# A change to a kernel

A Trainium2 kernel in Tile. Each change is traced through the code before it is run; then its result is given, and at the end why.

## The inputs

From the reference program:

~~~python
D_MODEL = 1024
BATCH = 1
SEQ = 1024
DEPTH = 1
DEC_BATCH = 8
DEC_SEQ = 8
PAST_LEN = 8192
PAGE_SIZE = 128
N_MIXERS = 4
G = D_MODEL // N_MIXERS
N_BLOCKS = 10
D_IN = N_BLOCKS * G
SC_WIDTH = 3
POOL_WINDOWS = (2, 4, 8, 16)
N_POOL = len(POOL_WINDOWS)
POOL_CH = G // N_POOL
POOL_BUF = max(POOL_WINDOWS) - 1
HGRN_HEADS = 4
HGRN_DK = G // HGRN_HEADS
HGRN_DV = G // HGRN_HEADS
HGRN_CHUNK = 64
CONF_WIDTH = 31
D_FF = -(-8 * D_MODEL // (3 * 256)) * 256
EPS = 1e-6
F_MIN = 1e-20
kernel_name = 'hybrid_shortconv_pool_hgrn2_conformer_step'
_drawn_inputs = setup_inputs
def setup_inputs(seed: int = 0) -> dict:
    key = jax.random.key(seed)
    ks = jax.random.split(key, 32)
    def nrm(k, shape, s):
        return jax.random.normal(k, shape, jnp.float32) * s
    def gain(k, shape):
        return 1.0 + 0.05 * jax.random.normal(k, shape, jnp.float32)
    return {
        'x_prompt': nrm(ks[0], (BATCH, SEQ, D_MODEL), 1.0),
        'x_sample': nrm(ks[1], (DEC_BATCH, DEC_SEQ, D_MODEL), 1.0),
        'state_conv': nrm(ks[2], (DEC_BATCH, DEPTH, SC_WIDTH - 1, G), 1.0),
        'state_pool': nrm(ks[3], (DEC_BATCH, DEPTH, POOL_BUF, G), 1.0),
        'state_hgrn': nrm(ks[4], (DEC_BATCH, DEPTH, HGRN_HEADS, HGRN_DK, HGRN_DV), 0.5),
        'state_conf': nrm(ks[5], (DEC_BATCH, DEPTH, CONF_WIDTH - 1, G), 0.5),
        'norm_mix_pre': gain(ks[6], (DEPTH, D_MODEL)),
        'norm_mix_post': gain(ks[7], (DEPTH, D_MODEL)),
        'w_in': nrm(ks[8], (DEPTH, D_MODEL, D_IN), D_MODEL ** -0.5),
        'conv_w': nrm(ks[9], (DEPTH, SC_WIDTH, G), SC_WIDTH ** -0.5),
        'pool_w': nrm(ks[10], (DEPTH, N_POOL, POOL_CH, POOL_CH), POOL_CH ** -0.5),
        'pool_scale': gain(ks[11], (DEPTH, G)),
        'hgrn_lb': nrm(ks[12], (DEPTH, G), 0.5),
        'hgrn_norm': gain(ks[13], (DEPTH, G)),
        'conf_dw': nrm(ks[14], (DEPTH, CONF_WIDTH, G), CONF_WIDTH ** -0.5),
        'conf_b': nrm(ks[15], (DEPTH, G), 0.02),
        'conf_ln_g': gain(ks[16], (DEPTH, G)),
        'conf_ln_b': nrm(ks[17], (DEPTH, G), 0.02),
        'w_out': nrm(ks[18], (DEPTH, N_MIXERS * G, D_MODEL), (N_MIXERS * G) ** -0.5),
        'norm_ffn_pre': gain(ks[19], (DEPTH, D_MODEL)),
        'norm_ffn_post': gain(ks[20], (DEPTH, D_MODEL)),
        'w_gate': nrm(ks[21], (DEPTH, D_MODEL, D_FF), D_MODEL ** -0.5),
        'w_up': nrm(ks[22], (DEPTH, D_MODEL, D_FF), D_MODEL ** -0.5),
        'w_down': nrm(ks[23], (DEPTH, D_FF, D_MODEL), D_FF ** -0.5),
    }
def setup_inputs(seed=0):
    import zlib
    import numpy as np
    out = dict(_drawn_inputs(seed))
    spreads = {}
    factors = {'hgrn_norm': 3.449, 'conf_b': 4.77, 'conf_ln_g': 2.777, 'conf_ln_b': 8.0}
    for name, (base, spread) in spreads.items():
        noise = np.random.default_rng([zlib.crc32(name.encode()), seed]).standard_normal(out[name].shape)
        drawn = base * np.exp(spread * noise) if base else spread * noise
        out[name] = __import__('jax').numpy.asarray(drawn.astype(out[name].dtype))
    for name, factor in factors.items():
        out[name] = (out[name] * factor).astype(out[name].dtype)
    return out
~~~

## The kernel

This version passes the check below. Parts that the changes do not touch are left out, as marked.

~~~python
from contextlib import ExitStack
from itertools import islice
import numpy as np
import concourse.bass as bass
import concourse.tile as tile
from concourse import mybir
F32 = mybir.dt.float32
F32R = mybir.dt.float32r
I32 = mybir.dt.int32
U32 = mybir.dt.uint32
AF = mybir.ActivationFunctionType
ALU = mybir.AluOpType
AX = mybir.AxisListType
PSUM = bass.MemoryType.PSUM
P = 128
SEQ = 1024
NB, TB = 8, 8
NT = SEQ + NB * TB
D = 1024
KT = D // P
G = 256
NF = 22
EPS = 1e-6
F_MIN = 1e-20
CH = [(0, 256), (256, 384), (640, 448)]
NG = SEQ // P
# ... lines 27 to 34 stand in the diff
MAGIC = 0x5F3759DF
_PAR = [("g_mix", 8), ("g_mixpost", 8), ("g_ffn", 8), ("g_ffnpost", 8), ("conv_w", 6), ("pool_scale", 2),
        ("lb", 2), ("hnorm", 2), ("dw", 62), ("cb", 2), ("lng", 2), ("lnb", 2)]
PCOL, _o = {}, 0
for _n, _c in _PAR:
    PCOL[_n] = _o
    _o += _c
NPAR = _o
C_ID, C_HO, C_INV, C_SEL, C_IC, C_BM = 0, 128, 130, 132, 134, 166
NCON = 174
def body(ctx, tc, xn, xT, win, wout, wgu, wdn, par, con, msk, poolw, s_conv, s_pool, s_hgrn, s_conf,
         yT, o_conv_p, o_pool_p, o_hgrn_p, o_conf_p, o_conv_s, o_pool_s, o_hgrn_s, o_conf_s, x1d, hd, hx):
    nc = tc.nc
    V, S, PE, GP, SY = nc.vector, nc.scalar, nc.tensor, nc.gpsimd, nc.sync
    cnt = [0]
    def T(pool, shape, tag, dt=F32, bufs=None):
        cnt[0] += 1
        kw = {} if bufs is None else {"bufs": bufs}
        return pool.tile(shape, dt, tag=tag, name=f"{tag}_{cnt[0]}", **kw)
    def TT(out, a, b, op=ALU.mult, eng=None):
        (eng or V).tensor_tensor(out, a, b, op)
    def TS(out, a, s1, s2, op0=ALU.mult, op1=ALU.add, eng=None):
        (eng or V).tensor_scalar(out=out, in0=a, scalar1=s1, scalar2=s2, op0=op0, op1=op1)
    def STT(out, a, s, b, op0=ALU.mult, op1=ALU.add, eng=None):
        (eng or V).scalar_tensor_tensor(out=out, in0=a, scalar=s, in1=b, op0=op0, op1=op1)
    def f32(ap):
        return ap.bitcast(F32)
    ph1, ph12 = ExitStack(), ExitStack()
    const = ctx.enter_context(tc.tile_pool(name="const", bufs=1, side="right"))
    xp = ctx.enter_context(tc.tile_pool(name="xp", bufs=1, side="right"))
    wp = ctx.enter_context(tc.tile_pool(name="wp", bufs=4, reuse_waits="tile"))
    mp = ph1.enter_context(tc.tile_pool(name="mp", bufs=1))
    yp = ph1.enter_context(tc.tile_pool(name="yp", bufs=1))
    prm = T(const, [P, NPAR], "prm")
    SY.dma_start(prm, par)
    cst = T(const, [P, NCON], "cst")
    SY.dma_start(cst, con)
# ... lines 72 to 76 left out
    V.memset(ones, 1.0)
    XH = [T(xp, [P, NT], f"xh{k}", F32R) for k in range(KT)]
    XL = [T(xp, [P, NT], f"xl{k}", F32R) for k in range(KT)]
    def rsqrt_steps(src, shape, scale, tag):
# ... lines 81 to 88 left out
        for _ in range(3):
# ... lines 90 to 93 left out
            STT(y, a, 1.5, y, ALU.add, ALU.mult)
            yield y
    def rsqrt(*args):
        for y in rsqrt_steps(*args):
            pass
        return y
    def load_w(src, kt=4):
        raw = T(wp, [P, 4 * P], "raw").rearrange("p (k c) -> p k c", c=P)
        SY.dma_start(raw, src)
        return raw
    def split_w(raw, hl):
        S.copy(hl[:, 0], raw)
        TT(hl[:, 1], raw, f32(hl[:, 0]), ALU.subtract)
    def mm_part(ps, hls, k, c):
        hl, kk, (o, n) = hls[k // 4], k % 4, CH[c]
        for wi, X in ((0, XH), (0, XL), (1, XH)):
            PE.matmul(ps[c][:, :n], hl[:, wi, kk], X[k][:, o:o + n], start=k == 0 and wi == 0 and X is XH,
                      stop=k == KT - 1 and wi == 1)
    def mm_unit(ps, hls, korder):
        for k in korder:
            hl, kk = hls[k // 4], k % 4
            for wi, X in ((0, XH), (0, XL), (1, XH)):
                for c, (o, n) in enumerate(CH):
                    PE.matmul(ps[c][:, :n], hl[:, wi, kk], X[k][:, o:o + n], start=k == korder[0] and wi == 0 and X is XH, stop=k == korder[-1] and wi == 1)
    mmp = ph12.enter_context(tc.tile_pool(name="mm", bufs=6, space=PSUM))
    smp = ph12.enter_context(tc.tile_pool(name="sm", bufs=2, space=PSUM))
    def sm():
        return T(smp, [P, 512], "sm")
    def mm3():
        return [T(mmp, [P, 512], "mm") for _ in CH]
    def ht(n=NT):
        return T(mp, [P, 16 + SEQ + NB * 24], "h", bufs=6)[:, :n]
    def zt(shape=None):
        return T(mp, shape or [P, NT], "z", bufs=2)
    def ut(n):
        return T(mp, [P, n], "u", bufs=2)
    ys = [T(yp, [P, NT], f"y{k}") for k in range(KT)]
    e = T(const, [P, 2], "lbe")
    mx = T(const, [P, 2], "lbm")
    V.tensor_copy(mx, prm[:, PCOL["lb"]:PCOL["lb"] + 2])
    TT(e, prm[:, PCOL["lb"]:PCOL["lb"] + 2], mx, ALU.subtract)
    S.activation(e, e, AF.Exp)
    V.reciprocal(mx, e)
# ... lines 137 to 139 left out
    TT(low, e, e, ALU.subtract)
    TS(oml, low, -1.0, 1.0)
    def tiny_stats(tiles, o, gr, scale, tag, pool, rhs=None, w=1):
        st = T(pool, [P, 512], "sm")
        if gr[-1][1] < P:
            V.memset(st[:, :w * len(gr)], 1.0)
        for i, (go, gn) in enumerate(gr):
            for j, t in enumerate(tiles):
                PE.matmul(st[:gn, i * w:(i + 1) * w], t[:, go - o:go - o + gn], ones[:, :1] if rhs is None else rhs,
                          start=j == 0, stop=j == len(tiles) - 1, skip_group_check=True)
        return rsqrt(st[:, :w * len(gr)], [P, w * len(gr)], scale, tag)
    def bcast(ps, col, n, off=0):
        PE.transpose(ps[:, off:off + n], col[:n].to_broadcast([n, P]), ident[:n, :n])
    def groups_in(o, n):
        return [(go, gn) for go, gn in GRP if o <= go < o + n]
    wraw, wq = {}, {}
    def load_unit(n):
        wraw[n] = [load_w(win[n][:, h * 4:h * 4 + 4]) for h in range(2)]
    def prep_unit(n):
        if n not in wraw:
            load_unit(n)
        wq[n] = []
        for raw in wraw.pop(n):
            hl = T(wp, [P, 2, 4 * P], "wop", F32R).rearrange("p w (k c) -> p w k c", c=P)
            split_w(raw, hl)
            wq[n].append(hl)
    UNITS = (10, 8, 12, 18, 16, 13, 19, 11, 9, 17, 4, 2, 6, 0, 5, 3, 7, 1, 14, 15)
    U0, U1, U2 = UNITS[:3]
    xs = [ys[i][:, :D] for i in range(KT)] + [ht(D)]
    for c, (o, n) in enumerate(CH):
        for i, (go, gn) in enumerate(GRP):
            if o <= go < o + n:
                SY.dma_start(xs[i][:gn], xn[go:go + gn, :])
# ... lines 173 to 175 left out
    V.memset(sst[2], 1.0)
    def x_idx(c):
        o, n = CH[c]
        return [i for i, (go, gn) in enumerate(GRP) if o <= go < o + n]
    def x_sq(c):
        ss = sst[c]
        for a, i in enumerate(x_idx(c)):
            gn = GRP[i][1]
            junk = ht(D)
            S.activation(junk[:gn], xs[i][:gn], AF.Square, accum_out=ss[:gn, a:a + 1])
            yield ss
    def x_norm(c, ss):
# ... lines 188 to 190 left out
        for a, i in enumerate(idx):
            gn = GRP[i][1]
            TS(xs[i][:gn], xs[i][:gn], r[:gn, a:a + 1], 0.0, eng=GP if c and a % 2 else V)
            yield
    def x_split(c, k):
        o, n = CH[c]
        ps = T(mmp, [P, 512], "mm") if k % 2 and c < 2 else sm()
        for i in x_idx(c):
            go, gn = GRP[i]
            PE.transpose(ps[:, go - o:go - o + gn], xs[i][:gn, k * P:(k + 1) * P], ident[:gn, :gn])
        S.activation(XH[k][:, o:o + n], ps[:, :n], AF.Copy, scale=pc("g_mix", k))
        STT(XL[k][:, o:o + n], ps[:, :n], pc("g_mix", k), f32(XH[k][:, o:o + n]), ALU.mult, ALU.subtract)
    with tc.manual_schedule(engines={mybir.EngineType.Activation, mybir.EngineType.DVE, mybir.EngineType.PE}):
        sq = [x_sq(c) for c in range(3)]
        def steps(g, n):
            for _ in range(n):
                next(g, None)
        for ss in sq[0]:
            pass
        steps(x_norm(0, ss), 99)
        prep_unit(U0)
        next(sq[1])
        ss1 = next(sq[1])
        x_split(0, 0)
        x_split(0, 1)
        next(sq[1])
        n1 = x_norm(1, ss1)
        pu = {u: [T(mmp, [P, 512], "mm")] for u in (U0,)}
        for k in range(2, KT):
# ... lines 220 to 222 left out
            if k >= 5:
                ss2 = next(sq[2])
        steps(n1, 99)
        next(sq[2])
# ... lines 227 to 229 left out
        pu[U0].append(T(mmp, [P, 512], "mm"))
        pu[U1] = [T(mmp, [P, 512], "mm")]
        for k in range(KT):
# ... lines 233 to 241 left out
        for k in range(4, KT):
# ... lines 243 to 245 left out
        pu[U0].append(T(mmp, [P, 512], "mm"))
        pu[U1].append(T(mmp, [P, 512], "mm"))
        for k in range(KT):
# ... lines 249 to 254 left out
        pu[U1].append(T(mmp, [P, 512], "mm"))
        load_unit(U2)
        for k in range(KT):
# ... lines 258 to 261 left out
    first, crit, bulk, due = [], [], [], []
    state = {"budget": 0.0, "tiny": 0}
    def fill(work, blocked):
        for g in list(work):
# ... lines 266 to 275 left out
    def hook(budget):
        state["budget"] += budget
        for cost, fn in due:
            fn()
            state["budget"] -= cost
        due.clear()
        blocked = []
        while state["budget"] > 0:
            cost = fill(first + crit, blocked)
            if cost is None:
                cost = fill(bulk, blocked)
                if cost is None:
                    break
            elif cost < 0:
                state["tiny"] += 1
                if state["tiny"] % 3 == 0:
                    cost -= fill(bulk, blocked) or 0.0
            state["budget"] -= abs(cost)
        state["budget"] = min(state["budget"], 0.0)
# ... lines 295 to 298 left out
        for _ in range(10000):
# ... lines 300 to 304 left out
    def take(**want):
        while any(free[r] < n for r, n in want.items()):
            yield None
        give(**{r: -n for r, n in want.items()})
# ... lines 309 to 316 left out
    def run(gen):
        for _ in gen:
            pass
    done = set()
    def after(name):
        while name not in done:
            yield None
    def wait(n=1):
        for _ in range(n):
# ... lines 326 to 328 left out
        yield from take(sm=1)
# ... lines 330 to 337 left out
        held = True
# ... lines 339 to 363 left out
    def evac(ps, out, func=AF.Copy):
# ... lines 365 to 370 left out
        yield from take(z=1)
        sg[j] = zt()
        evac(ps, sg[j], AF.Sigmoid)
        give(mm=3)
    def d_val(j, ps):
        yield from take(u=1)
# ... lines 377 to 381 left out
        while j not in sg:
# ... lines 383 to 389 left out
        give(mm=3, z=1)
# ... lines 391 to 420 left out
        give(u=1)
# ... lines 422 to 427 left out
        yield from take(h=2)
# ... lines 429 to 446 left out
        give(h=2)
# ... lines 448 to 464 left out
        yield from take(z=1)
        zu[j] = zt()
        evac(ps, zu[j])
        give(mm=3)
    def a_c(j, ps):
        while j not in zu:
            yield from wait(LW)
        yield from take(u=1)
# ... lines 473 to 482 left out
        give(mm=3, z=1)
# ... lines 484 to 497 left out
        give(u=1)
# ... lines 499 to 504 left out
        give(mm=3)
# ... lines 506 to 508 left out
        yield from take(u=1)
# ... lines 510 to 517 left out
        give(mm=3)
# ... lines 519 to 521 left out
    def b_pool(j, p, s):
        yield from wait(2 * LW)
        yield from take(h=2)
# ... lines 525 to 528 left out
        tiles = [ht(BW) for _ in range(2)]
        for i in range(steps):
            nxt = tiles[i % 2]
            lo = 2 * sh - 1
# ... lines 533 to 546 left out
        give(u=1, h=1)
# ... lines 548 to 557 left out
        give(h=1)
# ... lines 559 to 561 left out
        yield from take(h=1)
        f = ht()
        evac(ps, f, AF.Sigmoid)
        give(mm=3)
        HF[j] = f
    def c_q(j, ps):
        yield from take(h=1)
        q = ht()
        evac(ps, q, AF.Silu)
        give(mm=3)
# ... lines 572 to 574 left out
        yield from take(z=1)
        z = zt()
        evac(ps, z)
        give(mm=3)
        yield from wait(2 * LW)
        yield from take(v=1)
# ... lines 581 to 593 left out
        give(z=1)
# ... lines 595 to 598 left out
        while j not in HF:
            yield None
        f, q = HF[j], HQ[j]
        yield from take(h=1)
        S.activation(f, f, AF.Identity, scale=oml[:, j:j + 1], bias=low[:, j:j + 1])
        kk = ht()
        S.activation(kk, f, AF.Identity, scale=-1.0, bias=ones[:, :1])
# ... lines 606 to 658 left out
        yield from take(h=1)
# ... lines 660 to 684 left out
        give(h=2)
# ... lines 686 to 754 left out
        yield from take(sm=1)
        ps = sm()
        k_token(0, ps[:, :P])
        kt = k_evac(0, ps[:, :P])
        give(sm=1)
# ... lines 760 to 827 left out
        give(h=1)
        yield from take(z=1)
# ... lines 830 to 844 left out
        give(z=1, h=1)
        done.add(("hgrn", j))
    def c_g(j, ps):
        yield from take(z=1)
        z = zt()
        evac(ps, z, AF.Silu)
        give(mm=3)
# ... lines 852 to 856 left out
        give(z=1)
# ... lines 858 to 863 left out
    def prep_steps(n):
        for raw in wraw.pop(n):
            hl = T(wp, [P, 2, 4 * P], "wop", F32R).rearrange("p w (k c) -> p w k c", c=P)
# ... lines 867 to 869 left out
    def unit(n, ps):
        order = korder if n == UNITS[-1] else range(KT)
        for k in order:
            hl, kk = wq[n][k // 4], k % 4
# ... lines 874 to 883 left out
    rawp = [(wp, 4)]
    def wop(pools):
        pool, bufs = pools[turns["wop"] % len(pools)]
        turns["wop"] += len(pools) > 1
        return T(pool, [P, 2, 4 * P], "wop", F32R, bufs=bufs)
    def raw2k():
        pool, bufs = rawp[turns["raw"] % len(rawp)]
        turns["raw"] += 1
        return T(pool, [P, 2 * PW if bufs == 3 else 4 * P], "raw", bufs=bufs)[:, :4 * P]
    def split2k(raw, hl):
        S.copy(hl[:, 0], raw)
        TT(hl[:, 1], raw, f32(hl[:, 0]), ALU.subtract)
    def out_steps(pools):
        n = len(WO)
        WO.append([wop(pools) for h in range(2)])
        raws = [raw2k() for h in range(2)]
        for h in range(2):
            SY.dma_start(raws[h].rearrange("p (k c) -> p k c", c=P), wout[n][:, h * 4:h * 4 + 4])
        for h in range(2):
            yield 0.6
            split2k(raws[h], WO[n][h])
    def prep_out(pools):
        for _ in out_steps(pools):
            pass
    def put_y():
        for i, k in enumerate(korder):
            while reached[0] <= i:
                yield None
            yield from after(("y", k))
            for o, n in ([(0, NT)] if k != korder[-1] else [(o, PW) for o in PIECES]):
                S.copy(XH[k][:, o:o + n], ys[k][:, o:o + n])
                if n == NT:
                    yield None
                TT(XL[k][:, o:o + n], ys[k][:, o:o + n], f32(XH[k][:, o:o + n]), ALU.subtract)
                yield n * 0.0011
    with tc.manual_schedule(engines={mybir.EngineType.PE, mybir.EngineType.DVE}):
        for i, n in enumerate(UNITS):
            handler, j = HANDLERS[n]
            nxt = UNITS[i + 1] if i + 1 < len(UNITS) else None
            if n in pu:
                first.append(handler(j, pu[n]))
# ... lines 925 to 930 left out
            if nxt is not None:
                load_unit(nxt)
                first.append(chain(wait(3), prep_steps(nxt)))
# ... lines 934 to 937 left out
            first.append(handler(j, ps))
        bulk.insert(0, chain(out_steps([(wp, 4)]), out_steps([(wp, 4)])))
        until(lambda: not first and not crit and not bulk)
    ph1.close()
    ph12.close()
    psp = ctx.enter_context(tc.tile_pool(name="psp", bufs=8, space=PSUM, reuse_waits="tile"))
    def bank():
        return T(psp, [P, 512], "p")
    phm, phw, ph3a = (ExitStack() for _ in range(3))
    px = ctx.enter_context(tc.tile_pool(name="px", bufs=9, side="right", reuse_waits="tile"))
    pm = phm.enter_context(tc.tile_pool(name="pm", bufs=1, side="right", reuse_waits="tile"))
    wqa = ctx.enter_context(tc.tile_pool(name="wqa", bufs=1, reuse_waits="tile"))
    wqb = phw.enter_context(tc.tile_pool(name="wqb", bufs=1, reuse_waits="tile"))
    WOPS = [(wqa, 6)] * 2 + [(wp, 4)] * 4 + [(wqa, 6)] * 4
    LAG = 2
    def stats(sq, n):
        gr = [min(a, n - P) for a in range(0, n, P)]
        st = bank()
        for i, a in enumerate(gr):
            PE.matmul(st[:, i:i + 1], sq[:, a:a + P], ones[:, :1], start=True, stop=True, skip_group_check=True)
        return st[:, :len(gr)], gr
    def spread(r, gr):
        ps = bank()
        for i, a in enumerate(gr):
# ... lines 962 to 969 left out
    def project(q):
        o = PIECES[q]
        m, acc = M[q], A[q]
        group = 3 if q == 0 else 1
        order = (5, 6, 7, 0, 1, 2, 3, 4) if q == 3 else range(KT)
        for n0 in range(0, KT, group):
            nts = [order[i] for i in range(n0, min(n0 + group, KT))]
            ps = {nt: bank() for nt in nts}
            for part in ((korder[:-1], korder[-1:]) if group > 1 else (korder[:4], korder[4:])):
                for nt in nts:
                    while len(WO) < min(nt + 3, KT):
                        prep_out([(wqa if len(WO) < 5 else wqb, 6)])
                    for k in part:
                        for wi, X in ((0, XH), (0, XL), (1, XH)):
                            kk = (k % 4) * P
                            PE.matmul(ps[nt][:, :PW], WO[nt][k // 4][:, wi, kk:kk + P], X[k][:, o:o + PW],
                                      start=k == korder[0] and wi == 0 and X is XH, stop=k == korder[-1] and wi == 1)
                    if part[-1] == korder[-1]:
# ... lines 988 to 990 left out
                        sq = T(pm, [P, PW], "sq" if acc else "sqa", bufs=2)
                        S.activation(sq, ps[nt][:, :PW], AF.Square)
                        if acc:
                            due.append((0.36, lambda sq=sq: TT(acc[0], acc[0], sq, ALU.add)))
                        else:
                            acc.append(sq)
                    yield len(part) * 3
    def norm(sq, n, tag):
# ... lines 999 to 1002 left out
        for _ in range(LAG):
# ... lines 1004 to 1007 left out
    def residual(q):
        o = PIECES[q]
        m = M[q]
        x = [T(px, [P, 4, PW], "x") for _ in range(2)]
        for h in range(2):
            SY.dma_start(x[h], xTk[:, HALF[h], o:o + PW])
# ... lines 1014 to 1016 left out
        for h in range(2):
            TT(m[h], m[h], wide(rb[:, :PW]))
            yield 1.2
            TT(x[h], m[h], x[h], ALU.add)
            SY.dma_start(x1k[:, HALF[h], o:o + PW], x[h])
            yield 1.2
            for sq in sqs[1:]:
                TT(sqs[0], sqs[0], sq, ALU.add)
                yield 0.36
            new = [T(pm, [P, PW], "rq", bufs=3) if h or k else T(pm, [P, PW], "rqa", bufs=1) for k in range(3)]
            for k, sq in enumerate(new):
                S.activation(sq, x[h][:, k], AF.Square)
            sqs = sqs[:1] + new
            if not h:
                sqs.append(T(pm, [P, PW], "rq", bufs=3))
                S.activation(sqs[-1], x[h][:, 3], AF.Square)
        for i in range(3):
            TT(sqs[0], sqs[0], sqs[1 + i], ALU.add)
            yield 0.36
            if i == 0:
                sqs.append(T(pm, [P, PW], "rq", bufs=3))
                S.activation(sqs[-1], x[1][:, 3], AF.Square)
        TT(sqs[0], sqs[0], sqs[4], ALU.add)
        yield 0.36
        for _ in range(LAG):
            yield None
        rb = yield from norm(sqs[0], PW, f"b{q % 2}")
        for k in range(KT + 2):
            if k < KT:
                xk = x[k // 4][:, k % 4]
                STT(xk, xk, pc("g_ffn", k), rb[:, :PW], ALU.mult, ALU.mult)
                S.copy(XH[k][:, o:o + PW], xk)
                yield 0.42
            if k >= 2:
                xk = x[(k - 2) // 4][:, (k - 2) % 4]
                TT(XL[k - 2][:, o:o + PW], xk, f32(XH[k - 2][:, o:o + PW]), ALU.subtract)
# ... lines 1053 to 1056 left out
    def combos(pr):
        while not (2 * pr in X2 and 2 * pr + 1 in X2):
            yield None
        tiles = X2.pop(2 * pr) + X2.pop(2 * pr + 1)
        b11, b21, b12, b22 = tiles
        T1[pr] = b11
        TT(b11, b12, b11, ALU.subtract)
        yield 1.2
        TT(b12, b22, b12, ALU.subtract)
        yield 1.2
        TT(b22, b22, b11, ALU.subtract)
        yield 1.2
        TT(b21, b21, b22, ALU.subtract)
        yield 1.2
        TT_[pr] = tiles
    TT_ = {}
    def split_t(pr):
        tiles = TT_[pr]
        for name, t in (("t2", tiles[3]), ("t3", tiles[2]), ("t4", tiles[1])):
            hi = T(tpp, [P, 4, PW], f"{name}_{pr}", F32R)
            S.copy(hi, t)
            lo = T(px, [P, 4, PW], "x", F32R)
            TT(lo, t, f32(hi), ALU.subtract)
            TOP[name, pr] = hi, lo
            yield 1.2
    def put_t1(pr):
        o = PIECES[2 * pr + 1]
        for k in range(4):
            S.copy(XH[k][:, o:o + PW], T1[pr][:, k])
            TT(XL[k][:, o:o + PW], T1[pr][:, k], f32(XH[k][:, o:o + PW]), ALU.subtract)
            yield 0.36
    def load_hidden(i):
        blk = [raw2k() for _ in range(4)]
        for b in range(4):
            SY.dma_start(blk[b], wgu[i][:, b])
        return blk
    def prep_plain(i, pool, raws=None):
        if raws is None:
            raws = load_hidden(i)
            for _ in range(4):
                yield None
        hid[i] = [wop([pool]) for _ in range(4)]
        for raw, hl in zip(raws, hid[i]):
            split2k(raw, hl)
            yield 0.6
    def prep_hidden(i, gate=None):
        a11, a12, a21, a22 = load_hidden(i)
        h11 = wop(WOPS)
        split2k(a11, h11)
        yield 0.6
        s3 = T(pm, [P, 4 * P], "m", bufs=3) if gate else raw2k()
        TT(s3, a11, a21, ALU.subtract)
        yield 0.6
        TT(a21, a21, a22, ALU.add)
        yield 0.6
        TT(a11, a21, a11, ALU.subtract)
        yield 0.6
        hs2 = wop(WOPS)
        split2k(a11, hs2)
        yield 0.6
        hs1 = wop(WOPS)
        split2k(a21, hs1)
        yield 0.6
        h12 = wop(WOPS)
        split2k(a12, h12)
        yield 0.6
        TT(a12, a12, a11, ALU.subtract)
        yield 0.6
        hs3 = wop(WOPS)
        split2k(s3, hs3)
        yield 0.6
        h22 = wop(WOPS)
        split2k(a22, h22)
        yield 0.6
        while gate and gate[0]:
            yield None
        hs4 = wop(WOPS)
# ... lines 1134 to 1140 stand in the diff
        for q in pieces:
            o = PIECES[q]
            ps = [bank(), bank()]
            for r in range(2):
                for k in range(KT):
                    w = hid[i][2 * r + k // 4]
                    for wi, X in ((0, XH), (0, XL), (1, XH)):
                        PE.matmul(ps[r][:, :PW], w[:, wi, (k % 4) * P:(k % 4 + 1) * P], X[k][:, o:o + PW],
                                  start=k == 0 and wi == 0 and X is XH, stop=k == KT - 1 and wi == 1)
                    if k == 3:
                        yield 12
                if r == 0:
                    g0 = T(pm, [P, PW], "sq", bufs=2)
                    S.activation(g0, ps[0][:, :PW], AF.Silu)
                else:
                    def post(ps=ps[1], g0=g0, o=o):
                        hst = T(pm, [P, PW], "sqa", bufs=2)
                        TT(hst, ps[:, :PW], g0)
                        SY.dma_start(hd[i][:, o:o + PW], hst)
                    due.append((0.36, post))
                yield 12
    pe_order = tc.manual_schedule(engines={mybir.EngineType.PE, mybir.EngineType.DVE})
# ... lines 1163 to 1167 left out
    raws = load_hidden(PL[0])
    pj = project(3)
    drive(islice(pj, 6))
    prep = [prep_plain(PL[0], (wqb, 6), raws), prep_plain(PL[1], (wp, 4)), prep_plain(PL[2], (wqa, 6))]
    drive(islice(pj, 4))
    for _ in range(6):
        next(prep[0], None)
        state["budget"] -= 0.6
        drive(islice(pj, 1))
    crit[:] = [chain(*prep), res[0], res[1], res[3], res[2]]
    for i in range(NPL):
        run(prep[i])
        if i == 1:
            bulk.append(combos(0))
        for q in range(2):
            run(res[q])
            drive(plain(PL[i], q))
    run(res[2])
    drive(chain(plain(PL[0], 2), plain(PL[1], 2)))
    run(chain(*crit))
    del crit[:]
    bulk.append(combos(1))
    drive(plain(PL[0], 3))
    run(chain(*bulk))
    del bulk[:]
    phw.close()
    tpp = ctx.enter_context(tc.tile_pool(name="tpp", bufs=1, reuse_waits="tile"))
    gate = [True]
    bulk += [split_t(0), put_t1(0), split_t(1)]
    drive(chain(plain(PL[2], 2), plain(PL[1], 3)))
    bulk.insert(1, prep_hidden(0, gate))
    drive(plain(PL[2], 3))
    gate[0] = False
    bulk.append(put_t1(1))
    run(chain(*bulk))
# ... lines 1203 to 1206 left out
    phm.close()
    w4 = ctx.enter_context(tc.tile_pool(name="w4", bufs=1, reuse_waits="tile"))
    w3 = ph3a.enter_context(tc.tile_pool(name="w3", bufs=1, reuse_waits="tile"))
    def xop(name, pr):
        if name in ("t2", "t3", "t4"):
            return lambda kk, w: TOP[name, pr][w][:, kk]
        off, half = {"b11": (0, 0), "b21": (4, 0), "b22": (4, 1), "t1": (0, 1)}[name]
        o = PIECES[2 * pr + half]
        return lambda kk, w: (XH, XL)[w][off + kk][:, o:o + PW]
    OPS = ("b11", "t2", "t1", "b21", "t3", "b22", "t4")
    quads = {}
    def strassen(i, pr):
        a, b, c = bank(), bank(), bank()
        if i >= 2 * NPAIR:
            hst = T(w3, [P, 2, PW], "hst", bufs=2)
        else:
            if i % 2 == 0:
                quads[pr] = T(px, [P, 4, PW], "x")
            hst = quads[pr][:, 2 * (i % 2):2 * (i % 2) + 2]
        def prod(ps, wop, name, first):
            x = xop(name, pr)
            for kk in range(4):
                for wi, xi in ((0, 0), (0, 1), (1, 0)):
                    PE.matmul(ps[:, :PW], wop[:, wi, kk * P:(kk + 1) * P], x(kk, xi),
                              start=first and kk == 0 and wi == 0 and xi == 0, stop=kk == 3 and wi == 1,
# ... lines 1232 to 1236 left out
        p1 = buf("p1")
        S.copy(p1, a[:, :PW])
# ... lines 1239 to 1241 left out
        TT(u2, b[:, :PW], p1, ALU.add)
# ... lines 1243 to 1249 left out
        prod(b, s3, "t3", False)
        u3, c22 = buf("u3"), buf("c22")
        TT(u3, b[:, :PW], p1, ALU.add)
        TT(c22, c[:, :PW], u3, ALU.add)
        yield
        prod(b, a22, "t4", False)
        TT(p1, b[:, :PW], p1, ALU.add)
        yield
        prod(c, s4, "b22", False)
        TT(u2, c[:, :PW], u2, ALU.add)
        S.activation(u2, u2, AF.Silu)
        oa, ob = PIECES[2 * pr], PIECES[2 * pr + 1]
        TT(hst[:, 0], g0, p1)
        TT(hst[:, 1], u2, c22)
        if i >= 2 * NPAIR:
            SY.dma_start(hd[i][:, oa:oa + PW], hst[:, 0])
            SY.dma_start(hd[i][:, ob:ob + PW], hst[:, 1])
        elif i % 2:
            pair_sums(i // 2, pr)
        yield
    def pair_sums(p, pr):
        b11, b12, b21, b22 = (quads[pr][:, e] for e in range(4))
        t23 = T(w3, [P, 2, PW], "hst", bufs=2)
        t4 = T(w3, [P, PW], "t4", bufs=2)
        TT(t23[:, 1], b22, b12, ALU.subtract)
        TT(b12, b12, b11, ALU.subtract)
        TT(t23[:, 0], b22, b12, ALU.subtract)
        TT(t4, b21, t23[:, 0], ALU.subtract)
        for name, t in (("b11", b11), ("t1", b12), ("b21", b21), ("b22", b22), ("t2", t23[:, 0]), ("t3", t23[:, 1]), ("t4", t4)):
            SY.dma_start(hx[p][OPS.index(name)][:, pr * PW:(pr + 1) * PW], t)
    def together(*gens):
        for _ in zip(*gens):
# ... lines 1282 to 1307 stand in the diff
            for wi, xi in ((0, 0), (0, 1), (1, 0)):
# ... lines 1309 to 1317 stand in the diff
            self.items, self.raws, self.ahead = list(items), [], ahead
        def start(self):
            while self.items and len(self.raws) < self.ahead:
                begin, work = self.items.pop(0)
                self.raws.append((begin(), work))
        def step(self, n=1):
            for _ in range(n):
                self.start()
                if self.raws:
                    raw, work = self.raws.pop(0)
                    work(raw)
                    self.start()
    def x_item(g, e):
        p, name = 2 * g + e % 2, OPS[e // 2]
        def begin():
            raw = T(w4, [P, 2 * PW], "raw", bufs=3).rearrange("p (q c) -> p q c", c=PW)
# ... lines 1334 to 1343 stand in the diff
            o, n = DC[c]
            def begin():
                raw = raw2k()[:, :n]
                SY.dma_start(raw, hd[k][:, o:o + n])
# ... lines 1348 to 1369 stand in the diff
            SY.dma_start(raw.rearrange("p (k c) -> p k c", c=P), wdn[jj][:, 4 * g:4 * g + 4])
        return raws
    def prep_ws(raws, out):
        ra, rc = (r.rearrange("p (q k c) -> p q k c", q=2, k=2) for r in raws)
        a11, a12, a21, a22 = ra[:, :, 0], ra[:, :, 1], rc[:, :, 0], rc[:, :, 1]
        r1 = raw2k()
        s1, s2 = (r1[:, h * 2 * P:(h + 1) * 2 * P].rearrange("p (q c) -> p q c", c=P) for h in range(2))
        ha = wop(WOPS)
        split2k(raws[0], ha)
        yield
        TT(s1, a21, a22, ALU.add)
        TT(s2, s1, a11, ALU.subtract)
        yield
        h1 = wop(WOPS)
        split2k(r1, h1)
        yield
        hc = wop(WOPS)
        hi, lo = (hc[:, w, :2 * P].rearrange("p (q c) -> p q c", c=P) for w in range(2))
        S.copy(hi, a22)
        TT(lo, a22, f32(hi), ALU.subtract)
        yield
        TT(a21, a11, a21, ALU.subtract)
        TT(a22, a12, s2, ALU.subtract)
        yield
        h2 = wop(WOPS)
        split2k(raws[1], h2)
        at = {"b11": (ha, 0, 2), "b21": (ha, 1, 2), "t1": (h1, 0, 1), "t2": (h1, 2, 1), "t4": (hc, 0, 1), "t3": (h2, 0, 2),
              "b22": (h2, 1, 2)}
        out.update({n: [[h[:, w, (b + q * d) * P:(b + q * d + 1) * P] for q in range(2)] for w in range(2)]
                    for n, (h, b, d) in at.items()})
    def down2(g, j, pr, ws, accp):
        a, b, c = bank(), bank(), bank()
# ... lines 1402 to 1408 stand in the diff
        def add(jj, o, ps):
            y = acc[jj][:, o:o + PW]
            TT(y, ps[:, :PW], y, ALU.add)
        y = accp[pr][:, j]
        prod(a, "b11", True)
        yield
        if g == 0:
            S.copy(y, a[:, :PW])
        else:
            TT(y, a[:, :PW], y, ALU.add)
        for ps, name, first, jj, o in ((b, "t2", True, j, ob), (c, "t1", True, j + NQ, ob), (a, "b21", False, j, oa),
# ... lines 1420 to 1507 stand in the diff
    def finish(c, sqa, x1t):
        o, n = DC[c]
        st, gr = stats(sqa, n)
        for r in rsqrt_steps(st, [P, len(gr)], 1.0 / D, f"f{c}"):
            yield
        rb = spread(r, gr)
        yield
        for j in range(KT):
            y = acc[j][:, o:o + n]
            STT(y, y, pc("g_ffnpost", j), rb[:, :n], ALU.mult, ALU.mult)
            TT(y, y, x1t[j // 2][:, j % 2], ALU.add, eng=GP if j % 2 or c < 2 else V)
            SY.dma_start(yT[j * P:(j + 1) * P, o:o + n], y)
# ... lines 1520 to 1526 stand in the diff
            if 0 < i < len(steps):
                c, j = steps[i]
                wds[c, NL, j] = load_wd(NL, j, (hf, 1) if i % 3 == 1 else (wqa, 6))
                if c == 0:
                    wds[NL + 1, j] = load_wd(NL + 1, j, (wp, 4) if j < 4 else (wqa, 6))
        wds[0, NL, 0] = wds[NL, 0]
        ahead(1)
        x1 = {}
        for i, (c, j) in enumerate(steps):
            o, n = DC[c]
# ... lines 1537 to 1544 stand in the diff
            ps = bank()
            down(ps, NL, wds[c, NL, j], c, more=True)
            down(ps, NL + 1, wds[NL + 1, j], c, first=False)
            y = acc[j][:, o:o + n]
            TT(y, ps[:, :n], y, ALU.add)
            if j == 1:
                sqa = sq
            elif j:
# ... lines 1553 to 1558 stand in the diff
                TT(sqa, sqa, sq, ALU.add)
                prev, fin = fin, finish(c, sqa, x1[c])
                if c == len(DC) - 1:
                    next(fin)
                for _ in prev:
                    pass
        for _ in fin:
            pass
def _constants():
    con = np.zeros((P, NCON), np.float32)
    con[:, C_ID:C_ID + P] = np.eye(P)
    con[:64, C_HO] = 1
    con[64:, C_HO + 1] = 1
    for j in range(2):
        w = np.repeat([2 ** (2 * j + 1), 2 ** (2 * j + 2)], 64)
        con[:, C_INV + j] = 1.0 / w
        con[64:, C_SEL + j] = 1
        con[:, C_IC + 16 * j:C_IC + 16 * (j + 1)] = 1.0 / np.minimum(np.arange(16)[None] + 1, w[:, None])
    for b in range(NB):
        con[b * 8:(b + 1) * 8, C_BM + b] = 1
    s, t = np.arange(P)[:, None], np.arange(P)[None]
    m = [(s // 4 == t // 4) & (s <= t)]
    for b in (4, 8, 16):
        full = (s // (2 * b) == t // (2 * b)) & (s % (2 * b) < b)
        m.append(full[:, (np.arange(P) % (2 * b)) >= b])
    return con, np.concatenate(m, axis=1).astype(np.uint32)
_OUTS = [("yT", (D, NT)), ("conv_p", (2, P, 2)), ("pool_p", (2, P, 15)), ("hgrn_p", (2, P, 64)),
         ("conf_p", (2, P, 30)), ("conv_s", (2, P, 8, 2)), ("pool_s", (2, P, 8, 15)), ("hgrn_s", (2, P, 8, 64)),
         ("conf_s", (2, P, 8, 30)), ("x1", (D, NT)), ("hd", (NF, P, NT)), ("hx", (NPAIR, 7, P, 2 * PW))]
def kernel(**inputs):
    import concourse.bacc as bacc
    from concourse.bass_utils import run_bass_kernel_spmd as run
    a = {k: np.asarray(v) for k, v in inputs.items()}
    c = np.ascontiguousarray
    def units(w):
        return c(w.reshape(KT, P, -1, P).transpose(2, 1, 0, 3))
# ... lines 1595 to 1614 left out
    wgu = np.stack([units(a["w_gate"][0]), units(a["w_up"][0])], axis=2).reshape(NF, P, 4, 4 * P)
    wdn = c(a["w_down"][0].reshape(NF, P, KT, P).transpose(2, 1, 0, 3))
    ins = {"xn": c(x), "xT": c(x.T), "win": units(a["w_in"][0]), "wout": units(a["w_out"][0]), "wgu": wgu, "wdn": wdn, "par": c(np.concatenate(par, axis=1)),
# ... lines 1618 to 1620 left out
    args = [nc.dram_tensor(k, v.shape, mybir.dt.from_np(v.dtype), kind="ExternalInput").ap() for k, v in ins.items()]
# ... lines 1622 to 1624 left out
    r = run(nc, [ins], core_ids=[0]).results[0]
# ... lines 1626 to 1633 left out
~~~

## The check

Each version is built for the chip and then run in the instruction-level simulator with its race detector on. The run must end, and the outputs must be finite and agree with the reference within bounds. A version can fail by a data race, a semaphore race, a deadlock, NaN or inf, wrong values, a read of memory that it has not written, or a refusal by the build. The simulator fills memory that was never written with NaN and refuses most reads of bytes that still belong to an earlier tile. Tile gives a tile its slot at its first write; tiles of one tag take their slots in the order in which the code first writes them, while other ready work may be reordered; a deadlock over slots is found when the kernel is built.

## Change 1, to the kernel above

~~~diff
--- before.py
+++ after.py
@@ -27,8 +27,8 @@
 GRP = [(i * P, P) for i in range(NG)] + [(SEQ, NB * TB)]
 GO = [i * P for i in range(NG)] + [NT - P]
 PW = 272
-NPAIR = 6
-HG = [range(12, 14), range(14, 16), range(16, 19), range(19, 22)]
+NPAIR = 8
+HG = [range(16, 19), range(19, 22)]
 DC = [(0, 448), (448, 384), (832, 256)]
 PIECES = (0, 544, 272, 816)
 BIG = float(2.0 ** 33)
@@ -1134,7 +1134,7 @@
         split2k(a12, hs4)
         hid[i] = h11, hs2, hs1, h12, hs3, h22, hs4
     hid = {}
-    PL = (12, 13, 14)
+    PL = (16, 17, 18)
     NPL = len(PL)
     M, A = [{} for _ in range(4)], [[] for _ in range(4)]
     def plain(i, *pieces):
@@ -1282,26 +1282,24 @@
             pass
     phw.close()
     rawp.append((w4, 3))
-    for i in [i for i in range(NF) if i not in PL]:
-        if i > 0:
-            run(prep_hidden(i))
-        if i < NF - 1:
-            together(strassen(i, 0), strassen(i, 1))
-    for pr in range(2):
-        together(strassen(NF - 1, pr))
     hops = {}
     XS = [f"x{'hl'[i % 2]}{i // 2}" for i in range(2 * KT)]
-    def slot(i):
-        if i is None:
-            return T(px, [P, 4, PW], "x", F32R).rearrange("p a b -> p (a b)")
-        return T(xp, [P, NT], XS[i], F32R)
-    def load_wd(g, j, pool=None):
+    room = [None] * 4 + list(range(8)) + [None] * 3 + list(range(8, 16))
+    def take():
+        i = room.pop(0)
+        t = T(px, [P, 4, PW], "x", F32R).rearrange("p a b -> p (a b)") if i is None else T(xp, [P, NT], XS[i], F32R)
+        return i, t
+    def start_wd(g, j):
         ks = HG[g]
         raw = raw2k()[:, :len(ks) * P]
-        hl = wop([pool] if pool else WOPS)[:, :, :len(ks) * P]
         SY.dma_start(raw.rearrange("p (k c) -> p k c", c=P), wdn[j][:, ks[0]:ks[-1] + 1])
+        return raw
+    def split_wd(g, raw, pool=None):
+        hl = wop([pool] if pool else WOPS)[:, :, :len(HG[g]) * P]
         split2k(raw, hl)
         return hl
+    def load_wd(g, j, pool=None):
+        return split_wd(g, start_wd(g, j), pool)
     def down(ps, g, wd, c, more=False, first=True):
         o, n = DC[c]
         for kk, k in enumerate(HG[g]):
@@ -1309,9 +1307,9 @@
                 PE.matmul(ps[:, :n], wd[:, wi, kk * P:(kk + 1) * P], hops[k][xi][:, o:o + n],
                           start=first and kk == 0 and wi == 0 and xi == 0,
                           stop=not more and k == HG[g][-1] and wi == 1)
-    NL = len(HG) - 2
+    NL = 0
     NQ = KT // 2
-    SLOTS = [list(range(14)), [None] * 7 + [14, 15, 0, 1, 2, 3, 4], list(range(5, 14)) + [None] * 5]
+    NGP = NPAIR // 2
     xop2 = {}
     class Stream:
         def __init__(self, items, ahead):
@@ -1334,10 +1332,11 @@
             SY.dma_start(raw, hx[p][OPS.index(name)].rearrange("p (q c) -> p q c", c=PW))
             return raw
         def work(raw):
-            t = slot(SLOTS[g][e]).rearrange("p (w q c) -> p w q c", w=2, q=2)
+            i, t = take()
+            t = t.rearrange("p (w q c) -> p w q c", w=2, q=2)
             S.copy(t[:, 0], raw)
             TT(t[:, 1], raw, f32(t[:, 0]), ALU.subtract, eng=V if g == 0 and e % 2 else GP)
-            xop2[p, name] = t
+            xop2[p, name] = t, i
         return begin, work
     def h_items(k):
         def item(c):
@@ -1348,22 +1347,12 @@
                 return raw
             def work(raw):
                 if c == 0:
-                    hops[k] = [slot(2 * k - 30 + w if k > 15 else (None, None, None, None, 14, 15, 0, 1)[2 * (k - 12) + w]) for w in range(2)]
+                    hops[k] = [take()[1] for _ in range(2)]
                 hi, lo = (h[:, o:o + n] for h in hops[k])
                 S.copy(hi, raw)
-                TT(lo, raw, f32(hi), ALU.subtract, eng=V if k < 14 else GP)
+                TT(lo, raw, f32(hi), ALU.subtract, eng=GP)
             return begin, work
         return [item(c) for c in range(len(DC))]
-    def wd_item(g, j, pool=None):
-        ks = HG[g]
-        def begin():
-            raw = raw2k()[:, :len(ks) * P]
-            SY.dma_start(raw.rearrange("p (k c) -> p k c", c=P), wdn[j][:, ks[0]:ks[-1] + 1])
-            return raw
-        def work(raw):
-            wds[g, j] = wop([pool] if pool else WOPS)[:, :, :len(ks) * P]
-            split2k(raw, wds[g, j])
-        return begin, work
     def load_ws(g, j):
         raws = [raw2k() for _ in range(2)]
         for raw, jj in zip(raws, (j, j + NQ)):
@@ -1402,7 +1391,7 @@
         oa, ob = PIECES[2 * pr], PIECES[2 * pr + 1]
         def prod(ps, name, first):
             for q in range(2):
-                x = xop2[2 * g + q, name]
+                x = xop2[2 * g + q, name][0]
                 for wi, xi in ((0, 0), (0, 1), (1, 0)):
                     PE.matmul(ps[:, :PW], ws[name][wi][q], x[:, xi, pr], start=first and q == 0 and wi == 0 and xi == 0,
                               stop=q == 1 and wi == 1, skip_group_check=True)
@@ -1420,88 +1409,74 @@
                                        (b, "t3", False, j + NQ, ob), (c, "b22", False, j, ob), (b, "t4", False, j + NQ, oa)):
             prod(ps, name, first)
             yield
-            add(jj, o, ps)
-    def plain_steps(g, first, hook):
-        for j in range(KT):
-            ps = [bank() for _ in DC]
-            for c in range(len(DC)):
-                down(ps[c], g, wds[g, j], c)
-            hook(j)
-            for c, (o, n) in enumerate(DC):
-                y = acc[j][:, o:o + n]
-                if not first:
-                    TT(y, ps[c][:, :n], y, ALU.add)
-                elif c == 1:
-                    V.tensor_copy(y, ps[c][:, :n])
-                else:
-                    S.copy(y, ps[c][:, :n])
-    for k in HG[0]:
-        for begin, work in h_items(k):
-            work(begin())
-    wds = {(0, j): load_wd(0, j) for j in range(2)}
-    rawp.pop()
+            y = acc[jj][:, o:o + PW]
+            if g == 0 and name not in ("t3", "b22"):
+                S.copy(y, ps[:, :PW])
+            else:
+                TT(y, ps[:, :PW], y, ALU.add)
+    def add_p1(j, pr, eng=None):
+        for jj, q in ((j, 1), (j + NQ, 0), (j + NQ, 1)):
+            y = acc[jj][:, PIECES[2 * pr + q]:PIECES[2 * pr + q] + PW]
+            TT(y, accp[pr][:, j], y, ALU.add, eng=eng)
+    order = [(g, j) for g in range(NGP) for j in range(NQ)]
+    xs = Stream([x_item(g, e) for g in range(NGP) for e in range(14)], 3)
+    hs = Stream([i for k in range(16, NF) for i in h_items(k)], 2)
+    wsp = [{} for _ in order]
+    prep = []
+    wst = Stream([(lambda g=g, j=j: load_ws(g, j), lambda raws, i=i: prep.append(prep_ws(raws, wsp[i])))
+                  for i, (g, j) in enumerate(order)], 1)
+    rest = [i for i in range(NF) if i not in PL]
+    for i in rest[:-1]:
+        if i > 0:
+            run(prep_hidden(i))
+        together(strassen(i, 0), strassen(i, 1))
+        if i == rest[-3]:
+            xs.step(3)
+    run(prep_hidden(NF - 1))
+    wst.step()
+    together(strassen(NF - 1, 0), strassen(NF - 1, 1))
+    xs.step(1)
+    run(prep.pop())
+    xs.step(8)
     ph3a.close()
     hp = ctx.enter_context(tc.tile_pool(name="hp", bufs=1, reuse_waits="tile"))
     acc = [T(tpp, [P, 4, PW], f"t{j % 3 + 2}_{j // 3}").rearrange("p a b -> p (a b)") for j in range(6)]
     acc += [T(hp, [P, NT], f"acc{j}") for j in (6, 7)]
+    accp = [T(px, [P, 4, PW], "x") for _ in range(2)]
     hq = ExitStack()
-    rawp.append((hq.enter_context(tc.tile_pool(name="hq", bufs=1, reuse_waits="tile")), 3))
-    order = [(g, j) for g in range(NPAIR // 2) for j in range(NQ)]
-    xs = Stream([x_item(g, e) for g in range(NPAIR // 2) for e in range(14)], 3)
-    wsp = [{} for _ in order]
-    w_items = [wd_item(0, j) for j in range(2, KT)]
-    w_items += [(lambda g=g, j=j: load_ws(g, j), lambda raws, i=i: prep.append(prep_ws(raws, wsp[i]))) for i, (g, j) in enumerate(order)]
-    w_items += [wd_item(1, j) for j in range(KT)] + [wd_item(NL, 0), wd_item(NL + 1, 0, (wp, 4))]
-    wst = Stream(w_items, 2)
-    prep = []
-    xs.step(4)
+    rawp[-1] = hq.enter_context(tc.tile_pool(name="hq", bufs=1, reuse_waits="tile")), 3
+    wds, wraw = {}, []
     with tc.manual_schedule(engines={mybir.EngineType.Activation, mybir.EngineType.DVE, mybir.EngineType.PE}):
-        def hook(j):
-            if j < KT - 2:
-                wst.step()
-            elif j == KT - 2:
-                wst.step()
-                for _ in range(3):
-                    next(prep[0], None)
-            else:
-                for _ in prep.pop(0):
-                    pass
-            xs.step((2, 2, 2, 1, 1, 1, 1, 0)[j])
-        xs.start()
-        wst.start()
-        plain_steps(0, True, hook)
-        wst.ahead = 1
-        accp = [T(px, [P, 4, PW], "x") for _ in range(2)]
-        hs_ = Stream([i for k in (14, 15, 16) for i in h_items(k)], 2)
         for i, (g, j) in enumerate(order):
             wst.step()
             gens = [down2(g, j, pr, wsp[i], accp) for pr in range(2)]
             for e in range(8):
                 for gen in gens:
                     next(gen, None)
+                if j == NQ - 1 and e < 7:
+                    room += [xop2[2 * g + q, OPS[e]][1] for q in range(2)]
                 if prep:
                     next(prep[0], None)
-                elif i == len(order) - 1 and e == 3:
-                    wst.step()
-                if g < 2:
-                    lim = 14 * (g + 1) + (9 + max(0, min(5, e - 1)) if j == NQ - 1 else min(9, 2 + (7 * j + e) // 3))
-                    while 42 - len(xs.items) - len(xs.raws) < min(lim, 42):
+                if i == 0 and e < 2:
+                    xs.step()
+                elif i > 0 and e % 2 == 0 or j == NQ - 1 and e > 2:
+                    if room and (xs.items or xs.raws):
                         xs.step()
-                elif 7 * j + e > 1 and e % 3 == 1:
-                    hs_.step()
+                if g == NGP - 1:
+                    if e % 2 and (room[1:] or len(hs.items) % 3 != 1):
+                        hs.step()
+                    if e == 7:
+                        add_p1(j, 0, GP)
+                if i == len(order) - 1 and e in (0, 4, 1, 5):
+                    if e < 4:
+                        wraw.append(start_wd(e, 0))
+                    else:
+                        wds[e - 4, 0] = split_wd(e - 4, wraw.pop(0), (wp, 4) if e > 4 else None)
             del prep[:]
-        hs_.step(9)
-        wst.ahead = 2
-        p1 = [(pr, j, jj, q) for j in range(NQ) for jj, q in ((j, 1), (j + NQ, 0), (j + NQ, 1)) for pr in range(2)]
-        hs_ = Stream([i for k in range(17, 22) for i in h_items(k)], 2)
-        hs_.start()
-        def hook(j):
-            wst.step()
-            hs_.step(2)
-            for pr, j, jj, q in p1[3 * j:3 * j + 3]:
-                y = acc[jj][:, PIECES[2 * pr + q]:PIECES[2 * pr + q] + PW]
-                TT(y, accp[pr][:, j], y, ALU.add)
-        plain_steps(1, False, hook)
+        while hs.items or hs.raws:
+            hs.step()
+    hq.close()
+    rawp[-1] = w4, 3
     hq.close()
     rawp[-1] = w4, 3
     hf = ctx.enter_context(tc.tile_pool(name="hf", bufs=1, reuse_waits="tile"))
@@ -1520,7 +1495,7 @@
             yield
     with tc.manual_schedule(engines={mybir.EngineType.Activation, mybir.EngineType.DVE, mybir.EngineType.PE}):
         fin = iter(())
-        sqs3 = [t[:, h * 544:h * 544 + 544] for t in [T(px, [P, 4, PW], "x").rearrange("p a b -> p (a b)")] for h in range(2)]
+        sqs3 = [t[:, h * 544:h * 544 + 544] for t in [f32(take()[1])] for h in range(2)]
         sqs3.append(T(hf, [P, DC[0][1]], "sq"))
         steps = [(c, j) for c in range(len(DC)) for j in range(KT)]
         def ahead(i):
@@ -1537,8 +1512,10 @@
             ahead(i + 2)
             if j == 0:
                 x1[c] = []
+                if c == 1:
+                    room += [None] * 2
                 for m in range(KT // 2):
-                    t = T(px, [P, 4, PW], "x").rearrange("p a b -> p (a b)")[:, :2 * n]
+                    t = f32(take()[1][:, :2 * n])
                     t = t.rearrange("p (k t) -> p k t", k=2)
                     SY.dma_start(t, x1k[:, 2 * m:2 * m + 2, o:o + n])
                     x1[c].append(t)
@@ -1553,6 +1530,8 @@
                 TT(sqa, sqa, sq, ALU.add)
             sq = sqs3[abs(2 * (c % 2) - (j and 2 - j % 2))][:, :n]
             S.activation(sq, y, AF.Square)
+            if c == 0 and j % 2:
+                add_p1(j // 2, 1, GP)
             for _ in range((11, 1, 1, 1, 2, 1, 2, 1)[j]):
                 next(fin, None)
             if j == KT - 1:
~~~

### Trace

1. Diff, in order.
 - `NPAIR` 6 to 8, `HG` cut to 16..18 and 19..21: `hx` grows to 8 pairs, and `hd` is kept for k from 16.
 - `PL` becomes 16, 17, 18.
 - The `strassen` loop moves down. `slot` becomes `take()` over the list `room` (tags `x` in `px`, `xh*`/`xl*` in `xp`). `load_wd` splits into `start_wd` and `split_wd`.
 - `NL` = 0, `NGP` = 4.
 - `x_item` and `h_items` use `take()`. `wd_item` goes.
 - `down2` reads `xop2[...][0]`.
 - `plain_steps` goes. `add_p1` is new, and `acc` is now first written in `down2`. `xs` and `wst` start among the last hidden blocks (tag `raw` of `w4`). `rawp.pop()` goes, and `accp` moves.
 - `sqs3` and `x1` use `take()`. `add_p1` for `pr` 1 runs in the last pass. `hq.close()` stands twice.

2. Names. `def take()` rebinds the earlier generator `take(**want)` of the same function. Could a phase-1 generator call the new one? Those generators finish at `until(lambda: not first and not crit and not bulk)`, long before the new `def` executes. `wraw` likewise changes from dict to list after its last phase-1 use. The second `hq.close()` is a call on an empty ExitStack, so it does nothing. Closed.

3. `hx` shape: `_OUTS` uses `NPAIR`, and `pair_sums` runs for odd i below 16. With `rest` = 0..15, 19, 20, 21, p runs 0..7. `x_item` reads p = 2g + e % 2, with g up to 3, so at most 7. Every pair has a writer. `hd` for 16, 17, 18 comes from `plain`, and for 19, 20, 21 from `strassen` with `i >= 2 * NPAIR` = 16. `h_items` reads 16..21. Closed.

4. `acc` first write. `add` used to accumulate onto `plain_steps`' values. Now, at g = 0, `S.copy` is used unless the name is t3 or b22. The targets are t2 -> (j, ob), t1 -> (j+4, ob), b21 -> (j, oa), t3 -> (j+4, ob) added, b22 -> (j, ob) added, and t4 -> (j+4, oa) copied. Each of the four quarters is copied once before any add; b21's quarter (j, oa) receives no second product in that trip, and t4's is a copy. All four are written before g = 1 adds. Closed.

5. `add_p1` on GpSimd takes `accp` and `acc`, both SBUF tiles in fp32. The Trainium skill's PSUM page bars GpSimd from PSUM, and neither operand is in PSUM, so that page does not stand against this add.

6. Now the moved streams. The `rest` list gives `rest[-3]` = 19. The loop `for i in rest[:-1]` therefore runs ..., 19, 20, and after `together(strassen(19, 0), strassen(19, 1))` comes `xs.step(3)`, with `xs = Stream(..., 3)`.
 `start` fills `raws` to `ahead` = 3, and `step` pops one, works it and starts again:
 - trip 1: begin 0, 1, 2; work 0; begin 3.
 - trip 2: work 1; begin 4.
 - trip 3: work 2; begin 5.
 So items 3, 4 and 5 are left begun and unworked. Each `begin` writes `T(w4, [P, 2 * PW], "raw", bufs=3)` by DMA. Slots used: 0, 1, 2 by items 0..2, then the same three by items 3..5 once items 0..2 have been worked. All three `w4` slots of tag `raw` then belong to items 3, 4 and 5.

7. Who else uses that tag? `rawp.append((w4, 3))` stands unchanged before this, and the removed `rawp.pop()` came only after the hidden blocks. So `rawp` is [(wp, 4), (w4, 3)], and `raw2k` alternates on `turns["raw"] % len(rawp)`. The next trip, i = 20, runs `prep_hidden(20)`: `load_hidden` calls `raw2k` four times and `s3` makes five, so at least two of them are `raw` tiles of `w4`. Their first writes come after those of items 3..5 in the code, so the first of them needs the slot of item 3, 4 or 5. Is any of these slots freed without `prep_hidden(20)`?

8. Item 3's raw is read by its `work`, called by `xs.step(1)` after `strassen(NF - 1, ...)`. These passes need not follow code order strictly, so the data must decide. `work` does `i, t = take()`, and the fourth entry of `room` is None, hence a `px` tile of tag `x`, with 9 slots.
 Occupants: `split_t` stored a `lo = T(px, [P, 4, PW], "x", F32R)` for t2, t3, t4 in each of two `pr`, making 6. They are kept in `TOP` and read by every `strassen` up to 21 through `xop`. Items 0, 1 and 2 took three None entries, making 9, and they are last read by `down2`. The `quads` tiles end with `pair_sums(7, pr)` at i = 15, so they are what made those three slots free.
 The tenth tile, item 3's, therefore needs a `TOP` lo released, and that needs the products of `strassen(20)` and `strassen(21)`.

9. Could some `TOP` lo be released without a blocked raw? `strassen(20)` and `strassen(21)` multiply every `TOP` tile by weights from `hid[20]` and `hid[21]`. Each `prep_hidden` uses five raws, an odd count, so the parity flips between 20 and 21. In one of the two, a11, a21 and `s3` sit in `w4`; in the other, a12 and a22 do. The t3 product needs `s3` = a11 - a21, the t4 product needs a22, and the t2 product needs an operand built from these raws; each `lo` is held until both blocks have read it. In the block where a11 is in `w4`, `s3` cannot be built. In the block where a22 is in `w4`, `TT(a21, a21, a22, ALU.add)` cannot run, so `hs2` and `hs1` cannot be built, and later `wop` tiles of their tags wait behind them in code order.

10. The cycle, written out: DMA into the first `w4` raw of `prep_hidden(20)` waits for item 3's raw; its release waits for `S.copy(t[:, 0], raw)`; that waits for a `px` slot held by a `TOP` lo; that release waits for `strassen(20)` and `strassen(21)`; those wait for `hid[20]` and `hid[21]`, split from `w4` raws. Items 4 and 5 offer no way out: their `take()` gives `xh0` and `xl0` (XS 0 and 1), whose columns `strassen(21)` still reads as `b11` and `t1`, and tag `xh0` has one slot.

11. Was this separated earlier? Formerly the first `xs.step(4)` ran after every hidden block, with `rawp[-1]` in `hq`, so `w4`'s raws were the stream's alone. That separation is what the diff removes.

12. Remaining places. `px` later: four None, two `accp`, three None make 9, which agrees with `bufs=9`. `room += [...]` returns indices as the last j of a group passes, with the extension issued after the product's matmuls. `take()` in `xs.step` is guarded by `if room`. Nothing here fails earlier than step 10.

13. Forecast: names, shapes, DRAM coverage and first writes of `acc` hold. The three prefetched raws fill the `w4` slots that `prep_hidden(20)` needs, and their consumers need slots that only the last `strassen` frees. No reordering breaks that cycle, so the build should report a deadlock over slots before anything is simulated.

Verdict before the run: it deadlocks (chance of passing: 7 in 100).

### Result

The version deadlocked.

~~~text
DeadlockException: Deadlock detected!
Tile raw_1249_9941 (needed by I-9945, InstDMACopy from kernel.py::1091) is waiting for a slot of tag 'raw' of pool 'wp' (bufs=4); all of that tag's slots are held by raw_1216_9694, raw_1218_9696, raw_1221_9705, raw_1247_9939.
Tile x_1280_10190 (needed by I-10191, InstTensorCopy from kernel.py::1337) is waiting for a slot of tag 'x' of pool 'px' (bufs=9); all of that tag's slots are held by x_1210_9679, x_1212_9684, x_1214_9689, x_660_5200, x_662_5204, x_665_5222, x_668_5261, x_672_5279, x_675_5297.
Tile raw_1217_9695 (needed by I-9699, InstDMACopy from kernel.py::1091) is waiting for a slot of tag 'raw' of pool 'w4' (bufs=3); all of that tag's slots are held by raw_1211_9682, raw_1213_9687, raw_1215_9692.
Tile xh0_1287_10212 (needed by I-10213, InstTensorCopy from kernel.py::1337) is waiting for a slot of tag 'xh0' of pool 'xp' (bufs=1); all of that tag's slots are held by xh0_4_76.
Tile xl0_1289_10217 (needed by I-10218, InstTensorCopy from kernel.py::1337) is waiting for a slot of tag 'xl0' of pool 'xp' (bufs=1); all of that tag's slots are held by xl0_12_84.
If the tiles on a line above must be live at the same time, raise bufs= for their tag or give some of them another tag.
  line 1602, in kernel: with tile.TileContext(nc) as tc, ExitStack() as ctx:
~~~

## Trying a fix

Steps 6 to 10 found it: raw_1217 of `w4` (bufs=3) waits behind raw_1211, raw_1213 and raw_1215, items 3 to 5, begun by `xs.step(3)`. The prefetch must leave none begun. Separately, `add_p1(3, 1, GP)` at j = 7 changes `acc[7]` columns 272 to 447 after their square; it moves earlier.

~~~diff
--- before.py
+++ after.py
@@ -1432,5 +1432,7 @@
         together(strassen(i, 0), strassen(i, 1))
         if i == rest[-3]:
-            xs.step(3)
+            for _ in range(3):
+                begin, work = xs.items.pop(0)
+                work(begin())
     run(prep_hidden(NF - 1))
     wst.step()
@@ -1531,6 +1533,6 @@
             sq = sqs3[abs(2 * (c % 2) - (j and 2 - j % 2))][:, :n]
             S.activation(sq, y, AF.Square)
-            if c == 0 and j % 2:
-                add_p1(j // 2, 1, GP)
+            if c == 0 and j < NQ:
+                add_p1(j, 1, GP)
             for _ in range((11, 1, 1, 1, 2, 1, 2, 1)[j]):
                 next(fin, None)
~~~

Items 0 to 2 take the three free `px` slots and return their `w4` raws before `prep_hidden(20)`. Items 3 to 5 begin after the last hidden block, when the `TOP` tiles can go. The raw alternation is unchanged, and `room` supplies all 81 takes. Every `add_p1` for `pr` 1 now precedes the square that reads it. The remaining risk is a hidden slot wait in the last pass, where some lines of the helpers it calls are left out. Chance of passing: 84 in 100.

The patched version passed the check.

The run confirms that the deadlock is gone and the outputs are within bounds; the patched version was not run on a chip. The patch cures the slot cycle. It gives up beginning items 3 to 5 before the last two hidden blocks are done, while items 0 to 2 are still prefetched. No run tested the `add_p1` hunk alone. The printed code supports it, but the run does not prove that the old order would fail the check.

## Why change 1 failed

The deciding rule is in the message: a tile waits while every slot of its tag is held, so a raw begun ahead keeps its slot until its own work can run. Before the change, `xs.step(4)` first ran after all hidden blocks, with `rawp` switched to `hq`.

The code shows a second rule: a square must read a column only after the last addition that its norm should include. At c = 0 the first 448 columns are squared, and `add_p1` writes `acc[j + NQ]` from column 272.

On a chip. The build stops while the instructions are being ordered, so no program exists and nothing reaches a chip.

The trace in hindsight. The forecast was right, by the right cause. Steps 6 to 10 decided it, and the message confirms the slot counts.

Step 8 says that the `quads` tiles "made those three slots free". They hold one tile for each `pr`, so they freed two; with six `lo` tiles in nine slots, the third was free already.

Step 12 is false in "`take()` in `xs.step` is guarded by `if room`": only one call is. `xs.step(3)`, `xs.step(1)`, `xs.step(8)` and the call under `if i == 0 and e < 2`, which runs twice, are not. It does no harm, since they work 14 items and `room` starts with 23 entries.

Step 9's "Each `prep_hidden` uses five raws" holds for blocks 20 and 21, but not for the call with `gate`, whose `s3` comes from `pm`; the parity argument is untouched. Step 9's weight for the t2 product rests on left-out lines; t3 and t4 are printed. The trace did not compare `add_p1` at j = 7 with the square of `acc[7]` just before it. The patched version ran the later passes that the deadlock had hidden, with that call already moved.

To carry over. When a prefetching stream is moved ahead of code that draws from the same tag, count the items begun but not yet worked, and check that the destination slots their work needs can be freed without the code that is waiting for those raw slots. When an addition is deferred, check that it still comes before every statistic of the columns it changes.
